# A change to a kernel

A Trainium2 kernel in raw Bass. Each change is traced through the code before it is run; then its result is given, and at the end why.

## The inputs

From the reference program:

~~~python
D_MODEL = 1024
BATCH = 1
SEQ = 128
DEPTH = 1
DEC_BATCH = 1
DEC_SEQ = 1024
PAST_LEN = 128
GRID_W = 64
H_A = 8
DK_A = 128
DV_A = 128
D_QK = H_A * DK_A
D_VA = H_A * DV_A
CHUNK = 64
CONV_K = 4
CONV_PAD_L = 2
D_B = 1024
NB_B = 8
BW_B = D_B // NB_B
LRU_C = 8.0
EPS = 1e-6
OFF_QKV = 2 * D_QK + D_VA
OFF_ZA = OFF_QKV + D_VA
OFF_XB = OFF_ZA + D_B
OFF_ZB = OFF_XB + D_B
IN_COLS = OFF_ZB + 4 * H_A
kernel_name = 'hybrid_gdn_rglru_prefix_diffusion_step'
~~~

The reference program's inputs, by name, type and shape:

~~~text
x_prompt: float32 [1, 128, 1024]
x_sample: float32 [1, 1024, 1024]
state_a_fwd: float32 [1, 1, 8, 128, 128]
state_a_bwd: float32 [1, 1, 8, 128, 128]
state_b_fwd: float32 [1, 1, 1024]
state_b_bwd: float32 [1, 1, 1024]
c: float32 [1, 1024]
c_ctx: float32 [1024]
norm_w: float32 [1, 1024]
w_mod: float32 [1, 1024, 3072]
b_mod: float32 [1, 3072]
w_in: float32 [1, 1024, 6176]
conv_a_w: float32 [1, 4, 3072]
conv_a_b: float32 [1, 3072]
a_log_fwd: float32 [1, 8]
dt_bias_fwd: float32 [1, 8]
a_log_bwd: float32 [1, 8]
dt_bias_bwd: float32 [1, 8]
onorm_a_w: float32 [1, 128]
conv_b_w: float32 [1, 4, 1024]
conv_b_b: float32 [1, 1024]
lru_wa_fwd: float32 [1, 8, 128, 128]
lru_ba_fwd: float32 [1, 1024]
lru_wx_fwd: float32 [1, 8, 128, 128]
lru_bx_fwd: float32 [1, 1024]
lru_lambda_fwd: float32 [1, 1024]
lru_wa_bwd: float32 [1, 8, 128, 128]
lru_ba_bwd: float32 [1, 1024]
lru_wx_bwd: float32 [1, 8, 128, 128]
lru_bx_bwd: float32 [1, 1024]
lru_lambda_bwd: float32 [1, 1024]
w_proj_a: float32 [1, 1024, 1024]
w_proj_b: float32 [1, 1024, 1024]
w_gate: float32 [1, 1024, 2048]
b_gate: float32 [1, 2048]
w_out: float32 [1, 1024, 1024]
final_norm_w: float32 [1024]
~~~

## The kernel

This version passes the check below. Parts that the changes do not touch are left out, as marked.

~~~python
from contextlib import ExitStack
import concourse.bass as bass
import numpy as np
from concourse import mybir
F32 = mybir.dt.float32
F32R = mybir.dt.float32r
ALU = mybir.AluOpType
ACT = mybir.ActivationFunctionType
AX = mybir.AxisListType
P = 128
D = 1024
KT = D // P
H = 8
CTX, LAT = 128, 1024
TOK = CTX + LAT
NT = TOK // P
TG = 3
NG = NT // TG
GW = TG * P
DIRS = 2
NI = NT * DIRS
# ... lines 22 to 24 left out
TAPS, PAD_L = 4, 2
GAP = TAPS - 1
RAW = PAD_L + CTX + GAP + LAT + 1
CONV = RAW - GAP
LAT0 = CTX + GAP
EPS = 1e-6
LRU_C = 8.0
PA_CONV = 0
PA_NORM = 120
PB = 128
PB_LRU = PB
PB_GATE = PB + 88
# ... lines 37 to 40 left out
GR_NEGCUM, GR_EXPCUM = range(2)
HT = H * NT
# ... lines 43 to 49 left out
NM = M_ONE + 1
class Resident:
    def __init__(self, nc, ctx):
        sb = lambda name, shape, dt=F32: ctx.enter_context(nc.sbuf_tensor(name, shape, dt))
        self.ident = sb("ident", [P, P + 1])
        self.par = sb("par", [P, 3 * P])
        with nc.sbuf_tensor("xt", [P, KT, TOK], F32) as self.xt:
            pass
        self.hhi = sb("h_hi", [P, KT, TOK], F32R)
        self.hlo = sb("h_lo", [P, KT, TOK], F32R)
        self.gates = None
        self.rate = sb("lru_rate", [P, 2, DIRS, H])
# ... lines 62 to 64 left out
class Shared:
    def __init__(self, nc, ctx):
        sb = lambda name, shape, dt=F32: ctx.enter_context(nc.sbuf_tensor(name, shape, dt))
        self.wst = sb("w", [P, 2, KT, P])
        self.whi = sb("w_hi", [P, 2, KT, P], F32R)
        self.wlo = sb("w_lo", [P, 2, KT, P], F32R)
        with nc.sbuf_tensor("o_w_hi4", [P, D], F32R) as self.hi4, nc.sbuf_tensor("o_w_lo4", [P, D], F32R) as self.lo4:
# ... lines 72 to 82 left out
    return ap.rearrange("p (j c) -> p j c", c=P)
def split_product(pe, out, hi, lo, rhi, rlo, k, last, stop=True):
# ... lines 85 to 93 stand in the diff
        return act.activation(rows[:, 1, g * GW:(g + 1) * GW], src[:, 0:GW], ACT.Copy)
    if g == 0:
        act.activation(rows[:, 0, PAD_L:PAD_L + CTX], src[:, 0:CTX], ACT.Copy)
# ... lines 97 to 103 left out
def front_stage(nc, R, A, oa, rows, decay_rows, gate_rows, W):
    with ExitStack() as ctx:
# ... lines 106 to 110 left out
        B = 32
        Q = P // B
        BB = B * B
        wst, whi, wlo, dt = W.wst[:, 0], W.whi, W.wlo, W.dt
        R.gates = sb("gates", [P, 5, DIRS, H, NT])
        k2 = sb("d_k", [P, 2, CONV])
        q2 = sb("d_q", [P, CONV])
# ... lines 118 to 123 stand in the diff
        w1 = sb("d_w1", [P, NI, P])
        w2 = sb("d_w2", [P, NI, P])
        kq = sb("d_kq", [P, NI, P])
        with nc.sbuf_tensor("wg_hi", [P, KT, 4 * H], F32R) as wghi, nc.sbuf_tensor("wg_lo", [P, KT, 4 * H], F32R) as wglo:
            pass
        qg = sb("d_qg", [P, DIRS, NT, P])
# ... lines 130 to 141 stand in the diff
        gam = qgf[:, 1184:1328].rearrange("p (d h t) -> p d h t", d=DIRS, h=H)
# ... lines 143 to 152 stand in the diff
        craw = sb("c_cols", [P, 2, KT])
        gain = sb("gain", [P, 2, KT])
        shift = sb("shift", [P, 2, KT])
        ss, ms, rstd = (sb(n, [P, NT]) for n in ("ss", "ms", "rstd"))
        dtb, alog, ea = (sb(n, [P, DIRS, H]) for n in ("dt_bias", "a_log", "exp_a_log"))
        lu, lw, ll, lr = (sb(n, [P, DIRS * H]) for n in ("lam_u", "lam_w", "lam_l", "lam_r"))
# ... lines 159 to 174 left out
        bank = [ctx.enter_context(nc.psum_tensor(f"db{i}", [P, 512], F32)) for i in range(8)]
# ... lines 176 to 180 left out
        row_of = lambda h, c: row[2 if h == H - 1 and c == 3 else (h + (2, 0, 1, 2)[c]) % 3]
        spans = lambda g: ((PAD_L, 0, CTX), (PAD_L + LAT0, CTX, GW)) if g == 0 else ((PAD_L + GAP + g * GW, 0, GW),)
# ... lines 183 to 186 left out
        S = {n: sem("d_" + n) for n in (
            "w_in", "w_hi", "w_lo",  "proj_mm", "proj_out", "clear", "taps", "tap0", "silu", "sq_q", "ssq_mm", "ssq",
            "kt", "ssk", "kn", "ssk4", "nc", "root", "kk", "u", "bf", "bb", "bin", "uz", "x_set", "sol", "t1", "t2",
# ... lines 190 to 197 stand in the diff
        ctx.callback(nc.all_engine_barrier)
        ctx.callback(lambda: nc.clear_and_free_semaphores(sems))
# ... lines 200 to 204 left out
        sources = [
# ... lines 206 to 215 left out
        ]
        small = [(dtb[:, 0, :], bcast("dt_bias_fwd")), (dtb[:, 1, :], bcast("dt_bias_bwd")),
# ... lines 218 to 224 stand in the diff
        PRE, PERW = 3, 4
        X1 = PRE + PERW * (H - 1) + 3
# ... lines 227 to 232 left out
        def low_done(eng, j):
            h, c = divmod(j - PRE, PERW)
            if j == X1:
                eng.wait_ge(S["w_lo"], PRE + 2 * H + 1)
            elif j < PRE or c < 2 or j == 0:
# ... lines 238 to 243 stand in the diff
            return bank[4 + d if level == 1 else (2 + 2 * d + p if level == 2 else 2 * d + p)]
        def mt_bank(n):
            return bank[(0, 1, 3)[n % NG]]
        @block.sync
        def _(sp):
            def load(j):
                if j:
                    low_done(sp, j - 1)
                sp.dma_start(wst[:, :, :], w_in[:, :, column_of[j]:column_of[j] + P]).then_inc(S["w_in"], 16)
            def decay_in(h):
                for d in range(DIRS):
                    src = decay_rows[GR_NEGCUM * DIRS + d, h * NT:(h + 1) * NT, :].rearrange("t p -> (t p)").unsqueeze(0)
                    sp.dma_start(dt[:, d * NT:(d + 1) * NT, :].rearrange("p t c -> p (t c)"),
                                 src.broadcast_to([P, NT * P])).then_inc(S["gr_in"], 16)
            def state_in(h):
                if h:
                    sp.wait_ge(S["ov"], h * STEPS * DIRS)
                for d, name in enumerate(("state_a_fwd", "state_a_bwd")):
                    sp.dma_start(state[:, d, :], A[name][0, 0, h]).then_inc(S["st_in"], 16)
# ... lines 263 to 265 left out
            def x_load(t):
                src = A["x_prompt"][0] if t == 0 else A["x_sample"][0, (t - 1) * P:t * P, :]
# ... lines 268 to 303 stand in the diff
            sp.wait_ge(S["dec_out"], 16)
            decay_in(0)
            def gate_rows_in(ks):
# ... lines 307 to 317 left out
            for h in range(H):
# ... lines 319 to 342 left out
                for d in range(DIRS):
                    src = decay_rows[GR_EXPCUM * DIRS + d, h * NT + 1:(h + 1) * NT, :].rearrange("t p -> (t p)")
# ... lines 345 to 366 left out
        def _(pool):
# ... lines 368 to 371 left out
            for t in range(NT):
                pool.wait_ge(S["x_sq"], t + 1)
                pool.tensor_scalar(ms[:, t:t + 1], ss[:, t:t + 1], 1.0 / D, EPS, ALU.mult, ALU.add).then_inc(S["x_ms"], 1)
                pool.wait_ge(S["x_ms"], t + 1)
                pool.tensor_tensor(rstd[:, t:t + 1], ms[:, t:t + 1], half[:, 0, t:t + 1], ALU.pow
                                   ).then_inc(S["x_rstd"], 1)
            for padded in row:
                pool.memset(padded[:, 0:PAD_L], 0.0)
                pool.memset(padded[:, PAD_L + CTX:PAD_L + CTX + GAP], 0.0)
# ... lines 381 to 388 stand in the diff
                    pool.wait_ge(S["gr_in"], (h + 1) * DIRS * 16)
                    pool.affine_select(out=dt[:, ds_, :], in_=dt[:, ds_, :], compare_op=ALU.is_ge, fill=1e30, base=0,
# ... lines 391 to 401 left out
            def clear_tail(h):
                pool.memset(temp[:, 0:BB].rearrange("p (b n) -> p b n", n=B)[:, :, NI:B], 0.0).then_inc(S["tz"], 1)
# ... lines 404 to 406 left out
            pool.wait_ge(S["x_t"], NT)
# ... lines 408 to 414 stand in the diff
            for h in range(H):
# ... lines 416 to 453 left out
        @block.scalar
# ... lines 455 to 468 stand in the diff
                act.wait_ge(S["proj_mm"], gi + 1)
                evacuate_lru(act, rows, bank[6 + gi % 2], q).then_inc(S["proj_out"], 1)
# ... lines 471 to 497 left out
            def first_tap(h, s):
                dst, c, src = (k2[:, h % 2, :], v2[:, :], q2[:, :])[s], QKV[s], row_of(h - 1, s)
                par = lambda a: R.par[:, PA_CONV + (a * 3 + c) * H + h:PA_CONV + (a * 3 + c) * H + h + 1]
# ... lines 501 to 509 left out
            def silu(h, s):
                act.wait_ge(S["taps"], order(h, s) + 1)
                dst = (k2[:, h % 2, :], v2[:, :], q2[:, :])[s]
                act.activation(dst, dst, ACT.Silu).then_inc(S["silu"], 1)
# ... lines 514 to 521 left out
            def branch_sums(h):
                act.wait_ge(S["ov"], (h + 1) * STEPS * DIRS)
                act.wait_ge(S["o0"], h + 1)
                for t in range(NT):
                    src = kacc[:, 0, :] if t == 0 else bank[(t - 1) // 4][:, (t - 1) % 4 * P:((t - 1) % 4 + 1) * P]
                    act.activation(cb_[:, t * P:(t + 1) * P], src, ACT.Square, accum_out=sso[:, t:t + 1]
                                   ).then_inc(S["osq"], 1)
            def branch_scale(h):
                act.wait_ge(S["ro"], h + 1)
                for t in range(NT):
                    src = kacc[:, 0, :] if t == 0 else bank[(t - 1) // 4][:, (t - 1) % 4 * P:((t - 1) % 4 + 1) * P]
# ... lines 533 to 541 left out
            def normalise(t):
                act.wait_ge(S["x_rstd"], t + 1)
                if t >= 2:
                    act.wait_ge(S["x_t"], t - 1)
                act.activation(xn[t % 2], x[t % NX], ACT.Copy, scale=rstd[:, t:t + 1]).then_inc(S["x_n"], 1)
            for t in range(NT):
                act.wait_ge(S[f"x{t % NX}"], 16 * (t // NX + 1))
                if t:
                    act.wait_ge(S["x_sq"], t)
# ... lines 551 to 575 stand in the diff
            act.wait_ge(S["gates_raw"], 2)
            act.activation(lu[:, :], lr[:, :], ACT.Exp, scale=-1.0).then_inc(S["act_exp"], 1)
            act.wait_ge(S["dve_w"], 2)
            act.activation(gl, gw, ACT.Ln).then_inc(S["act_ln"], 1)
            act.activation(ll[:, :], lw[:, :], ACT.Ln).then_inc(S["act_ln"], 1)
# ... lines 581 to 588 stand in the diff
            act.activation(flat(G_EXPCUM), bank[2][:, 0:NI * H], ACT.Exp).then_inc(S["cum_exp"], 1)
            act.wait_ge(S["cum_mm"], 2)
# ... lines 591 to 601 stand in the diff
            for n in range(NI):
# ... lines 603 to 655 left out
                def first_blocks(ns):
                    for b in range(2):
                        bs = slice(b * B, (b + 1) * B)
                        act.activation(w2[bs, ns, bs], amat[bs, :].rearrange("p (b n) -> p n b", n=B)[:, ns, :], ACT.Copy
                                       ).then_inc(S["w2c"], 1)
# ... lines 661 to 735 left out
        def _(pe):
            ident = R.ident[:, 0:P]
            ones = R.ident[:, P:P + 1]
            def project(j, g, ks=range(KT)):
                gi = j * NG + g
# ... lines 741 to 751 stand in the diff
            def turned(out, src, g):
                for t in range(TG * g, TG * (g + 1)):
                    mm = pe.transpose(out[:, t % TG * P:(t % TG + 1) * P], src(t), ident)
# ... lines 755 to 758 left out
                turned(out, lambda t: kacc[:, t, :], g).then_inc(S["ot"], 1)
# ... lines 760 to 775 stand in the diff
                        mm = pe.transpose(bank[4][:, j * P:(j + 1) * P], rows_in_[:, j, :], ident)
                    mm.then_inc(S["rows_t"], 1)
                if t:
                    pe.wait_ge(S["x_e"], t)
                pe.wait_ge(S["x_n"], t + 1)
                for k in range(KT):
# ... lines 782 to 823 stand in the diff
            tri_at = lambda m: tri[:, m * P:(m + 1) * P]
            sums = ((tri_at(M_TRIU), tri_at(M_TRIL)), (tri_at(M_STRIL), tri_at(M_STRIU)), (ones_, ones_))
            for n, pair in enumerate(sums):
                for d in range(DIRS):
# ... lines 828 to 843 stand in the diff
                key = lambda t: k2[:, h % 2, tile_at(t):tile_at(t) + P]
                query = lambda t: q2[:, tile_at(t):tile_at(t) + P]
                value = lambda t: v2[:, tile_at(t):tile_at(t) + P]
# ... lines 847 to 1004 left out
        def _(dve):
            n_own = [0]
            def link(ins):
                n_own[0] += 1
                ins.then_inc(S["own"], 1)
                dve.wait_ge(S["own"], n_own[0])
# ... lines 1011 to 1027 left out
            def lru_tap(a):
                par = lambda at: R.par[:, PB_LRU + at * H:PB_LRU + at * H + 1]
                if a == 0:
                    dve.wait_ge(S["proj_out"], (block_of(H - 1, 0) + 1) * NG)
                    dve.wait_ge(S["kqt"], H * NG * DIRS)
                    ins = dve.tensor_scalar(W.xc, rows[:, 0, 0:CONV], par(0), par(4), ALU.mult, ALU.add)
                else:
                    dve.wait_ge(S["tap_x"], a)
                    ins = dve.scalar_tensor_tensor(out=W.xc, in0=rows[:, 0, a:a + CONV], scalar=par(a), in1=W.xc,
# ... lines 1037 to 1049 left out
            def low(j):
                dve.wait_ge(S["w_hi"], j + 1)
                dve.tensor_tensor(wlo[:, j % 2], wst[:, :, :], whi[:, j % 2].bitcast(F32),
                                  ALU.subtract).then_inc(S["w_lod"], 1)
# ... lines 1054 to 1057 left out
            link(dve.scalar_tensor_tensor(out=sct[:, :], in0=sct[:, :], scalar=1.0,
                                          in1=craw[:, :, :].rearrange("p a k -> p (a k)"), op0=ALU.add, op1=ALU.mult))
# ... lines 1060 to 1067 stand in the diff
                    dve.tensor_scalar(R.par[:, PB + 40:PB + 72], R.par[:, PB + 40:PB + 72], 0.5, None, ALU.mult)
                    dve.tensor_scalar(R.par[:, B_SCALE:B_SCALE + KT], R.par[:, B_SCALE:B_SCALE + KT], 1.0, None, ALU.add)
                    link(dve.tensor_scalar(R.par[:, PB_GATE:PB_GATE + 16], R.par[:, PB_GATE:PB_GATE + 16], 0.5, None,
                                           ALU.mult))
                dve.wait_ge(S["x_t"], t + 1)
                for half_ in range(2):
# ... lines 1074 to 1092 stand in the diff
                dve.wait_ge(S["h_hi"], k + 1)
                dve.tensor_tensor(R.hlo[:, k, :], hf[:, k % 2, :], R.hhi[:, k, :].bitcast(F32), ALU.subtract
                                  ).then_inc(S["h_lo"], 1)
            for k in range(KT):
                if k >= 2:
                    dve.wait_ge(S["h_lo"], k - 1)
                for a, ts in ((0, slice(0, CTX)), (1, slice(CTX, TOK))):
# ... lines 1100 to 1109 stand in the diff
            for d in range(DIRS):
                ins = dve.tensor_tensor(gx[:, :, d, :], graw[:, :, 2 * d * H:(2 * d + 1) * H],
                                        dtb[:, d, :].unsqueeze(1).broadcast_to([P, NT, H]), ALU.add)
            link(ins)
            gxf = gx.rearrange("p t d h -> p (t d h)")
            lam = R.par[:, PB + 72:PB + 88]
# ... lines 1116 to 1120 left out
            dve.tensor_scalar(gw, gu, 1.0, None, ALU.add).then_inc(S["dve_w"], 1)
            dve.tensor_scalar(lw[:, :], lu[:, :], 1.0, None, ALU.add).then_inc(S["dve_w"], 1)
            link(dve.tensor_scalar(ea[:, :, :], ea[:, :, :], -1.0, None, ALU.mult))
            dve.wait_ge(S["dve_w"], 2)
            def softplus(out, u, w, r, ln, xx, sign):
                link(dve.reciprocal(r, w))
                link(dve.tensor_scalar(out, w, -1.0, None, ALU.add))
                link(dve.tensor_tensor(out, u, out, ALU.subtract))
                link(dve.tensor_tensor(out, out, r, ALU.mult))
                dve.wait_ge(S["act_ln"], 2)
                link(dve.tensor_tensor(out, out, ln, ALU.add))
                link(dve.tensor_scalar(r, xx, sign, 0.0, ALU.mult, ALU.max))
                link(dve.tensor_tensor(out, out, r, ALU.add))
            softplus(gt, gu, gw, gr, gl, gxf, 1.0)
            sp_ = gt.rearrange("p (t d h) -> p t d h", t=NT, d=DIRS)
            for d in range(DIRS):
                ins = dve.tensor_tensor(gam[:, d], sp_[:, :, d, :].rearrange("p t h -> p h t"),
                                        ea[:, d, :].unsqueeze(2).broadcast_to([P, H, NT]), ALU.mult)
            ins.then_inc(S["gates_raw"], 1)
            dve.wait_ge(S["act_th"], DIRS)
# ... lines 1141 to 1152 stand in the diff
                dve.wait_ge(S["ssq_mm"], h + 1)
                dve.tensor_scalar(ssq[:, h % 2, :], bank[5][:, 0:NT], P * EPS, P * EPS * EPS, ALU.mult,
                                  ALU.add).then_inc(S["ssq"], 1)
                dve.wait_ge(S["ssk"], (h + 1) * NT)
                dve.tensor_scalar(ssk4[:, :], ssk[:, :], EPS, None, ALU.add).then_inc(S["ssk4"], 1)
# ... lines 1158 to 1166 left out
                for g in range(NG):
                    dve.wait_ge(S["kk"], h * NG + g + 1)
                    for d in range(DIRS):
                        if g == 0:
                            dve.wait_ge(S["dexp"], h * NI + (d + 1) * NT)
                        for t in range(TG * g, TG * (g + 1)):
                            ins = dve.scalar_tensor_tensor(out=umat[:, d * NT + t, :],
# ... lines 1174 to 1176 left out
                        ins.then_inc(S["u"], 1)
                    if h and g == 1:
                        norms(h - 1)
# ... lines 1180 to 1185 stand in the diff
                    dve.wait_ge(S["w1d"], h * 2)
                for b in range(Q):
                    bs = slice(b * B, (b + 1) * B)
# ... lines 1189 to 1198 left out
                def solve(k):
                    n, m = B - 1 - k, k + 1
                    prod = tmp[:, 0:n * m].rearrange("p (i c) -> p i c", c=m)
                    low_rows = xmat[:, (k + 1) * B:BB].rearrange("p (i c) -> p i c", c=B)[:, :, 0:m]
# ... lines 1203 to 1278 left out
def tail_stage(nc, R, A, oa, ob, gb, gate_rows, rows, W):
    with ExitStack() as ctx:
# ... lines 1281 to 1286 left out
        wst, whi, wlo, xc, gw = W.wst, W.whi, W.wlo, W.xc, W.gw
        with nc.sbuf_tensor("l_tg", [P, 4, CONV], F32) as tg:
# ... lines 1289 to 1315 left out
        bank = [ctx.enter_context(nc.psum_tensor(f"mb{i}", [P, 512], F32)) for i in range(8)]
# ... lines 1317 to 1323 left out
        HALF = D // 2
# ... lines 1325 to 1328 left out
        S = {n: sem("t_" + n) for n in (
            "w_hi", "w_lo", "mm", "x1_mm", "xc_hi", "xc_lo", "gw_hi", "gw_lo", "gate_mm", "gate_t", "taps", "own", "z_t", "z2", "a", "th", "a2",
            "m", "root", "p", "b", "scan", "states", "out", "store", "nb_t", "nb", "nb_out", "xz_out", "gate", "gb_out0", "gb_out1", "gb_in",
             "o_in0", "o_in1", "o_in2", "o_hi", "o_lo", "tile", "fold", "mix", "mix_hi", "mix_lo",
            "gate_in", "half", "x_in0", "x_in1", "o_mm", "scaled", "y", "ss", "ms", "rs", "fin", "store0", "store1", "g_half")}
# ... lines 1334 to 1383 left out
        par = lambda at, i: R.par[:, PB_LRU + at * H + i:PB_LRU + at * H + i + 1]
# ... lines 1385 to 1397 left out
            def load(j):
                if j >= 2:
                    sp.wait_ge(S["w_lo"], j - 1)
                sp.dma_start(wst[:, slot(j), :, :], source(stream[j])).then_inc(S[f"w_in{j % 2}"], 16)
# ... lines 1402 to 1511 left out
            def high(item):
                j = place[item]
                act.wait_ge(S[f"w_in{j % 2}"], 16 * (j // 2 + 1))
                if item == 1:
                    act.wait_ge(S["x1_mm"], 1)
                elif 2 <= item < NB:
                    act.wait_ge(S["mm"], (item - 1) * NG)
                elif item == NB:
                    act.wait_ge(S["store"], 16 * H)
                    act.wait_ge(S["gb_out0"], 16 * KT // 2)
                    act.wait_ge(S["gb_out1"], 16 * KT // 2)
                elif item >= NB + KT - 2:
                    act.wait_ge(S["mm"], (item - KT + 1) * NG)
                act.activation(whi_of(item), wst[:, slot(j)], ACT.Copy).then_inc(S["w_hi"], 1)
            def evac(p, g):
                kind, i = blocks[p]
                act.wait_ge(S["mm"], p * NG + g + 1)
                if kind == "x":
                    if g == 0:
                        act.wait_ge(S["taps"], i - 1)
                    evacuate_lru(act, rows, bank_of(p, g), g).then_inc(S["xz_out"], 1)
                elif kind == "z":
                    if g == 0:
                        act.wait_ge(S["z2"], i)
                    evacuate_lru(act, rows, bank_of(p, g), NG + g).then_inc(S["xz_out"], 1)
                elif kind == "g":
                    br, m = i % 2, i // 2
                    if br and g == 0 and m >= 2:
                        act.wait_ge(S[f"gb_out{m % 2}"], 16 * (m // 2))
                    dst = gst[:, m % 2, tok(g)] if br else mixed[:, m, tok(g)]
                    at = PB_GATE + br * KT + m
                    act.activation(dst, bank_of(p, g)[:, 0:GW], ACT.Tanh, scale=0.5,
                                   bias=R.par[:, at:at + 1]).then_inc(S["gate"], 1)
# ... lines 1545 to 1652 left out
            def project(p):
                pe.wait_ge(S["w_lo"], place[p] + 1)
                groups = [(g, (k,)) for k in range(KT) for g in range(NG)] if p in by_channel else [
                    (g, range(KT)) for g in range(NG)]
                for g, ks in groups:
                    if ks[0] == 0:
                        free(bank_of(p, g))
                    if g == 0 and p in (FIRST_A, FIRST_B):
                        pe.wait_ge(S["o_lo"], (p == FIRST_B) * KT + ks[0] + 1)
                    for k in ks:
                        mm = product(p, g, k)
                    if ks[-1] == KT - 1:
                        mm.then_inc(S["mm"], 1)
                        used[bank_of(p, g).name] = (out_sem(p), out_count(p, g))
                    elif p in (FIRST_A - 1, FIRST_B - 1, NB - 1) and g == NG - 1:
                        mm.then_inc(S["tile"], 1)
# ... lines 1669 to 1716 left out
            def link(ins):
                n_own[0] += 1
                ins.then_inc(S["own"], 1)
                dve.wait_ge(S["own"], n_own[0])
# ... lines 1721 to 1846 left out
def build(nc, A):
# ... lines 1848 to 1850 left out
    decay_rows = nc.dram_tensor("decay_rows", (2 * DIRS, HT, P), F32, kind="Internal").ap()
    gate_rows = nc.dram_tensor("gate_rows", (2, D), F32, kind="Internal").ap()
    with ExitStack() as ctx:
        R = Resident(nc, ctx)
        rows = ctx.enter_context(nc.sbuf_tensor("padded_rows", [P, 2, RAW], F32))
        W = Shared(nc, ctx)
# ... lines 1857 to 1865 left out
def kernel(**inputs):
# ... lines 1867 to 1870 left out
    for name in _INS:
        a = np.ascontiguousarray(inputs[name])
        arrays[f"in_{name}"] = a
        args[name] = nc.dram_tensor(f"in_{name}", a.shape, mybir.dt.from_np(a.dtype), kind="ExternalInput").ap()
    arrays["in_consts"] = constants()
    args["consts"] = nc.dram_tensor("in_consts", (P, NM * P), F32, kind="ExternalInput").ap()
    for name, shape in _OUTS:
        args[name] = nc.dram_tensor(f"out_{name}", shape, F32, kind="ExternalOutput").ap()
# ... lines 1879 to 1881 left out
~~~

## The check

Each version is built for the chip and then run in the instruction-level simulator with its race detector on. The run must end, and the outputs must be finite and agree with the reference within bounds. A version can fail by a data race, a semaphore race, a deadlock, NaN or inf, wrong values, a read of memory that it has not written, or a refusal by the build. The simulator fills memory that was never written with NaN and refuses most reads of bytes that still belong to an earlier tile. The race detector takes semaphore waits and drains, with what follows from them, as order. Queue order serves between TensorE's matmuls and transposes, except in the row-tile case below; on another engine it does not order a compute instruction's write after an earlier compute instruction's read, whatever the distance. It also counts as data races, when nothing orders them, two engines on one PSUM bank and 32-partition quadrant, reads included; two matmuls from different row tiles of one tiling mode into one bank and quadrant; and two Pool instructions in which different Q7 cores both read or both write the same 16 partitions, the cores being counted from each operand's start partition. A wait on an engine's compute instruction covers its earlier compute instructions. Most reads of SBUF or PSUM bytes last written under another tensor's name are refused, padding included.

## Change 1, to the kernel above

~~~diff
--- before.py
+++ after.py
@@ -85,9 +85,6 @@
     pe.matmul(out, hi, rhi, start=(k == 0), stop=False)
     pe.matmul(out, hi, rlo, start=False, stop=False)
     return pe.matmul(out, lo, rhi, start=False, stop=(last and stop))
-def keep_busy(pe, out, ident, n):
-    for _ in range(n):
-        pe.matmul(out, ident, ident, start=True, stop=True)
 def evacuate_lru(act, rows, src, q):
     g = q % NG
     if q >= NG:
@@ -118,6 +115,9 @@
         v2 = sb("d_v", [P, CONV])
         row2 = sb("d_row2", [P, RAW])
         cb_ = sb("d_cb", [P, CONV])
+        with nc.sbuf_tensor("v_w_hi", [P, KT, P], F32R) as vhi, nc.sbuf_tensor("v_w_pad", [P, P], F32), \
+                nc.sbuf_tensor("v_w_lo", [P, KT, P], F32R) as vlo:
+            pass
         kn = sb("d_kn", [P, NT, P])
         vt = sb("d_vt", [P, NT, P])
         umat = sb("d_u", [P, NI, P])
@@ -130,12 +130,12 @@
         flat_of = lambda v: v[:, :, :].rearrange("p t c -> p (t c)")
         hf = flat_of(umat).rearrange("p (a c) -> p a c", a=2)
         xsq = hf[:, 0, 0:D]
-        x = (flat_of(w1)[:, 0:D], flat_of(w1)[:, D:2 * D], flat_of(w2)[:, 0:D])
-        xn = (flat_of(w2)[:, D:2 * D], flat_of(dt)[:, 0:D])
+        x = (flat_of(w1)[:, 0:D], flat_of(w1)[:, D:2 * D], flat_of(w2)[:, 0:D], flat_of(w2)[:, D:2 * D])
+        xn = (flat_of(dt)[:, 0:D], flat_of(dt)[:, D:2 * D])
         wg = flat_of(w1)[:, 2 * D:2 * D + 256].rearrange("p (k n) -> p k n", k=KT)
         kqf = flat_of(kq)
-        tri, ones_, gfeat, dec_rows = (kqf[:, 0:512], kqf[:, 512:640], kqf[0:4 * H, 640:640 + TOK],
-                                       kqf[0:HT, 640 + TOK:NI * P].rearrange("p (a c) -> p a c", a=4))
+        tri, ones_, modrow, dec_rows = (kqf[:, 0:512], kqf[:, 512:640], kqf[0:2, 640:640 + 512],
+                                        kqf[0:HT, 640 + TOK:NI * P].rearrange("p (a c) -> p a c", a=4))
         qgf = qg[:, :, :, :].rearrange("p d t c -> p (d t c)")
         rows_in_ = qgf[:, 512:896].rearrange("p (a c) -> p a c", a=3)
         graw = qgf[:, 896:1184].rearrange("p (t n) -> p t n", t=NT)
@@ -143,10 +143,10 @@
         gx = qgf[:, 1328:1472].rearrange("p (t d h) -> p t d h", t=NT, d=DIRS)
         gu, gw, gl, gr, gt = (qgf[:, 1472 + 144 * i:1616 + 144 * i] for i in range(5))
         temp = W.wst[:, 1].rearrange("p k n -> p (k n)")
-        wmod = (flat_of(kn)[:, 0:D], flat_of(vt)[:, 0:D], temp[:, 0:D], cb_[:, 0:D])
+        wmod = tuple(v[:, 0:D].rearrange("p (k a n) -> p k a n", k=2, a=2) for v in (
+            flat_of(kn), flat_of(vt), temp, cb_, q2, v2, k2[:, 0, :], k2[:, 1, :]))
         wlast = (k2[:, 0, 0:D], v2[:, 0:D], cb_[:, 0:D])
         NL = len(wlast)
-        modrow = k2[0:2, :, :].rearrange("p a c -> p (a c)")
         crow = v2[0:2 * KT, 0:P]
         sc = sb("silu_c", [P, 2, KT])
         sct = sb("silu_c_tanh", [P, 2 * KT])
@@ -190,8 +190,8 @@
             "w1d", "w1p", "w2c", "w2p", "w_lod", "tz", "vt_mm", "vt", "kq_mm", "kqt", "mt", "mt_out", "it", "it_out", "eg_in",
             "qg", "gr_in", "dsel", "dexp", "st_in", "p1", "vnu", "p2", "vk", "vn", "p3", "st", "st0", "ov",
             "consts_in", "rows_in", "small_in", "rows_zero", "c_in", "c_t", "c_done", "sil_c_t", "silu_c", "ident_in", "wm0", "wm1",
-            "wm2", "wm3", "x0", "x1", "x2", "rows_t", "par_done", "mod_k", "mod_row", "mod_t", "mod", "x_sq", "x_ms", "x_rstd", "x_n", "x_t",
-            "x_e", "wg_hi", "wg_lo", "h_f", "h_hi", "h_lo", "g_mm", "g_row", "g_t", "g_copy", "act_exp", "dve_w", "act_ln",
+            "wm2", "wm3", "wm4", "wm5", "wm6", "wm7", "x0", "x1", "x2", "x3", "rows_t", "par_done", "mod_part", "mod_k", "mod_row", "mod_t", "mod", "x_sq", "x_ms", "x_rstd", "x_n", "x_t",
+            "x_e", "wg_hi", "wg_lo", "h_f", "h_hi", "h_lo", "g_mm", "g_copy", "act_exp", "dve_w", "act_ln",
             "act_th", "gates_raw", "beta", "cum_mm", "cum_exp", "dec_t", "dec_copy", "dec_out", "gl_in0", "gl_in1", "gl_in2", "gl_mm",
             "gl_copy", "gl_bias", "gl_row", "gl_out", "o0", "osq", "osum", "ro", "kacc", "z2", "ot", "fin", "own", "tap_x", "xtaps")}
         S["oa_store"], S["st_store"] = W.sems["oa_store"], W.sems["st_store"]
@@ -218,7 +218,7 @@
                  (alog[:, 0, :], bcast("a_log_fwd")), (alog[:, 1, :], bcast("a_log_bwd")),
                  (wg, A["w_in"][0, :, 6 * D:6 * D + 4 * H].rearrange("(k p) n -> p k n", p=P))]
         consts = [(tri, A["consts"][:, 0:M_ID * P]), (ones_, A["consts"][:, M_ONE * P:NM * P])]
-        NW, NX = 4, 3
+        NX, NC, PARTS = 4, KT // 2, 4
         B_SHIFT, B_SCALE = PC + 32, PC + 40
         order = lambda h, s: 3 * h + ((0, 2, 1)[s] if h == 0 else s)
         QKV = (1, 2, 0)
@@ -238,6 +238,8 @@
                 eng.wait_ge(S["w_lo"], j + 1 if j < PRE else PRE + 2 * h + c + 1)
             else:
                 eng.wait_ge(S["w_lod"], 2 * h + c - 1)
+        def proj_bank(gi):
+            return bank[2 + gi if gi < 2 * NG else 1 if gi == 2 * NG else 6 + gi % 2]
         def step_tile(s, d):
             return s if (s == 0 or d == 0) else NT - s
         def back_bank(level, d, p):
@@ -268,36 +270,47 @@
                 if t >= NX:
                     sp.wait_ge(S["x_n"], t - NX + 1)
                 sp.dma_start(x[t % NX], src).then_inc(S[f"x{t % NX}"], 16)
-            def mod_load(n):
-                if n >= NW:
-                    sp.wait_ge(S["mod_k"], n - NW + 1)
-                sp.dma_start(wmod[n % NW], A["w_mod"][0, n // 2 * P:(n // 2 + 1) * P, n % 2 * D:(n % 2 + 1) * D]
-                             ).then_inc(S[f"wm{n % NW}"], 16)
+            def mod_load(c, q):
+                if c >= 2:
+                    sp.wait_ge(S["mod_part"], (c - 2) * PARTS + q + 1)
+                n = c % 2 * PARTS + q
+                src = A["w_mod"][0, 2 * q * P:2 * (q + 1) * P, 0:2 * D].rearrange(
+                    "(k p) (a c n) -> c p k a n", p=P, a=2, c=NC)[c]
+                for k in range(2):
+                    sp.dma_start(wmod[n][:, k], src[:, k]).then_inc(S[f"wm{n}"], 16)
             for a, src in enumerate((A["c_ctx"], A["c"][0])):
                 sp.dma_start(crow[a * KT:(a + 1) * KT, :], src.rearrange("(k p) -> k p", p=P)).then_inc(S["c_in"], 16)
-            x_load(0)
-            x_load(1)
+            for t in range(NX):
+                x_load(t)
             sp.wait_ge(S["rows_zero"], 1)
-            for t in range(NT):
-                if t < KT:
-                    mod_load(2 * t)
-                    mod_load(2 * t + 1)
-                if t + 2 < NT:
-                    x_load(t + 2)
-                if t in (1, 2):
-                    for c, r, src, n in sources[(t - 1) * 9:t * 9]:
-                        sp.dma_start(rows_in_[r:r + n, c, :], src).then_inc(S["rows_in"], 16)
-                elif t == 3:
-                    for dst, src in small:
-                        sp.dma_start(dst, src).then_inc(S["small_in"], 16)
-                elif t == 4:
-                    load(0)
-                elif t == 5:
-                    for dst, src in consts:
-                        sp.dma_start(dst, src).then_inc(S["consts_in"], 16)
-                elif t == 7:
-                    load(1)
+            for c, r, src, n in sources[0:9]:
+                sp.dma_start(rows_in_[r:r + n, c, :], src).then_inc(S["rows_in"], 16)
+            mod_load(0, 0)
+            x_load(4)
+            mod_load(0, 1)
+            for c, r, src, n in sources[9:18]:
+                sp.dma_start(rows_in_[r:r + n, c, :], src).then_inc(S["rows_in"], 16)
+            x_load(5)
+            mod_load(0, 2)
+            for dst, src in small:
+                sp.dma_start(dst, src).then_inc(S["small_in"], 16)
+            x_load(6)
+            mod_load(0, 3)
+            load(0)
+            x_load(7)
+            mod_load(1, 0)
+            x_load(8)
+            mod_load(1, 1)
+            mod_load(1, 2)
+            mod_load(1, 3)
+            load(1)
+            for dst, src in consts:
+                sp.dma_start(dst, src).then_inc(S["consts_in"], 16)
+            for q in range(PARTS):
+                mod_load(2, q)
             load(2)
+            for q in range(PARTS):
+                mod_load(3, q)
             load(3)
             sp.wait_ge(S["dec_copy"], 1)
             sp.dma_start(decay_rows.rearrange("a r p -> r a p"), dec_rows).then_inc(S["dec_out"], 16)
@@ -381,8 +394,8 @@
                 pool.memset(padded[:, RAW - 1:RAW], 0.0).then_inc(S["clear"], 1)
             def low(j):
                 pool.wait_ge(S["w_hi"], j + 1)
-                pool.tensor_tensor(wlo[:, j % 2], wst[:, :, :], whi[:, j % 2].bitcast(F32),
-                                   ALU.subtract).then_inc(S["w_lo"], 1)
+                hi, lo = (vhi[:, :, :], vlo[:, :, :]) if j == 2 else (whi[:, j % 2], wlo[:, j % 2])
+                pool.tensor_tensor(lo, wst[:, :, :], hi.bitcast(F32), ALU.subtract).then_inc(S["w_lo"], 1)
             def select_decays(h):
                 for d in range(DIRS):
                     ds_ = slice(d * NT, (d + 1) * NT)
@@ -408,7 +421,7 @@
             pool.wait_ge(S["wg_lo"], 1)
             pool.memset(w1[:, :, :], 0.0).then_inc(S["clear"], 1)
             pool.memset(w2[:, :, :], 0.0).then_inc(S["clear"], 1)
-            pool.wait_ge(S["mod_k"], 2 * KT)
+            pool.wait_ge(S["mod_k"], NC - 1)
             clear_tail(0)
             low(3)
             select_decays(0)
@@ -455,14 +468,16 @@
         def _(act):
             def high(j):
                 act.wait_ge(S["w_in"], 16 * j + 16)
-                if j >= 2:
+                if j == 2:
+                    act.wait_ge(S["mod_k"], NC - 1)
+                elif j > 2:
                     act.wait_ge(S["proj_mm"], (j - 1) * NG)
-                act.activation(whi[:, j % 2], wst[:, :, :], ACT.Copy).then_inc(S["w_hi"], 1)
+                act.activation(vhi[:, :, :] if j == 2 else whi[:, j % 2], wst[:, :, :], ACT.Copy).then_inc(S["w_hi"], 1)
             def evac(j, g, dst):
                 gi = j * NG + g
                 act.wait_ge(S["proj_mm"], gi + 1)
                 for at, lo, hi in spans(g):
-                    ins = act.activation(dst[:, at:at + hi - lo], bank[6 + gi % 2][:, lo:hi], ACT.Copy)
+                    ins = act.activation(dst[:, at:at + hi - lo], proj_bank(gi)[:, lo:hi], ACT.Copy)
                 ins.then_inc(S["proj_out"], 1)
             def evac_lru(j, g, q):
                 gi = j * NG + g
@@ -551,25 +566,23 @@
                 act.activation(xsq, x[t % NX], ACT.Square, accum_out=ss[:, t:t + 1]).then_inc(S["x_sq"], 1)
                 if t:
                     normalise(t - 1)
+                if t == 7:
+                    high(0)
             normalise(NT - 1)
             act.wait_ge(S["small_in"], 16 * len(small))
             act.activation(wghi[:, :, :], wg, ACT.Copy).then_inc(S["wg_hi"], 1)
-            high(0)
-            high(1)
             act.wait_ge(S["x_sq"], NT)
             for k in range(KT):
+                if k == 1:
+                    high(1)
+                elif k == 7:
+                    high(2)
                 act.wait_ge(S["h_f"], k + 1)
                 act.activation(R.hhi[:, k, :], hf[:, k % 2, :], ACT.Copy).then_inc(S["h_hi"], 1)
-            for g in range(NG):
-                act.wait_ge(S["g_mm"], 1)
-                act.activation(gfeat[:, g * GW:(g + 1) * GW], bank[5 + g][0:4 * H, 0:GW], ACT.Copy).then_inc(S["g_row"], 1)
             act.wait_ge(S["clear"], 5)
-            for g in range(NG):
-                act.wait_ge(S["proj_mm"], g + 1)
-                for at, lo, hi in spans(g):
-                    ins = act.activation(row_of(-1, 0)[:, at:at + hi - lo], bank[2 + g][:, lo:hi], ACT.Copy)
-                ins.then_inc(S["proj_out"], 1)
-            high(2)
+            for j, s in ((0, 0), (1, 2)):
+                for g in range(NG):
+                    evac(j, g, row_of(-1, s))
             act.wait_ge(S["gates_raw"], 1)
             act.activation(gu, gt, ACT.Exp, scale=-1.0).then_inc(S["act_exp"], 1)
             act.activation(ea[:, :, :], alog[:, :, :], ACT.Exp).then_inc(S["act_exp"], 1)
@@ -581,8 +594,6 @@
             for d in range(DIRS):
                 act.activation(R.gates[:, G_BETA, d].rearrange("p h t -> p t h"),
                                graw[:, :, (2 * d + 1) * H:(2 * d + 2) * H], ACT.Tanh, scale=0.5).then_inc(S["act_th"], 1)
-            evac(1, 0, row_of(-1, 2))
-            evac(1, 1, row_of(-1, 2))
             flat = lambda kind: R.gates[:, kind].rearrange("p d h t -> p (d h t)")
             act.wait_ge(S["cum_mm"], 1)
             act.activation(flat(G_NEGCUM), bank[2][:, 0:NI * H], ACT.Copy, scale=-1.0).then_inc(S["cum_exp"], 1)
@@ -591,11 +602,11 @@
             act.activation(flat(G_EXPREST), bank[3][:, 0:NI * H], ACT.Exp).then_inc(S["cum_exp"], 1)
             act.wait_ge(S["cum_mm"], 3)
             act.activation(flat(G_EXPALL), bank[4][:, 0:NI * H], ACT.Exp).then_inc(S["cum_exp"], 1)
-            evac(1, 2, row_of(-1, 2))
+            evac(2, 0, row_of(-1, 1))
+            silu(0, 0)
+            evac(2, 1, row_of(-1, 1))
             high(3)
-            silu(0, 0)
-            for g in range(NG):
-                evac(2, g, row_of(-1, 1))
+            evac(2, 2, row_of(-1, 1))
             silu(0, 2)
             square_q(0)
             act.wait_ge(S["cum_exp"], 4)
@@ -741,11 +752,12 @@
                 if ks[0] == 0:
                     if g == 0:
                         low_done(pe, j)
-                    if gi >= 2:
+                    if gi > 2 * NG:
                         pe.wait_ge(S["proj_out"], gi - 1)
                 ts = slice(g * GW, (g + 1) * GW)
+                hi, lo = (vhi, vlo) if j == 2 else (whi[:, j % 2], wlo[:, j % 2])
                 for k in ks:
-                    mm = split_product(pe, bank[6 + gi % 2][:, 0:GW], whi[:, j % 2, k, :], wlo[:, j % 2, k, :],
+                    mm = split_product(pe, proj_bank(gi)[:, 0:GW], hi[:, k, :], lo[:, k, :],
                                        R.hhi[:, k, ts], R.hlo[:, k, ts], k, k == KT - 1)
                 if ks[-1] == KT - 1:
                     mm.then_inc(S["proj_mm"], 1)
@@ -760,16 +772,27 @@
             pe.wait_ge(S["ident_in"], 16)
             pe.wait_ge(S["c_in"], 32)
             pe.transpose(bank[4][:, 0:2 * KT], crow, R.ident[0:2 * KT, 0:2 * KT]).then_inc(S["c_t"], 1)
-            keep_busy(pe, bank[7][:, 0:P], ident, 9)
             pe.wait_ge(S["silu_c"], 1)
+            def modulation(c, q):
+                n = c % 2 * PARTS + q
+                pe.wait_ge(S[f"wm{n}"], 32 * (c // 2 + 1))
+                if q == 0 and c:
+                    pe.wait_ge(S["mod_row" if c == 1 else "mod"], 1 if c == 1 else 3 * (c - 1))
+                for k in range(2):
+                    mm = pe.matmul(bank[c == 1 and 0 or 1][0:2, :], sc[:, :, 2 * q + k],
+                                   wmod[n][:, k].rearrange("p a n -> p (a n)"), start=(q == 0 and k == 0),
+                                   stop=(q == PARTS - 1 and k == 1))
+                mm.then_inc(S["mod_part"], 1)
+                if q == PARTS - 1:
+                    pe.matmul(bank[4][0:1, 448:449], ident[:, 0:1], ident[:, 0:1], start=True, stop=True
+                              ).then_inc(S["mod_k"], 1)
+            def mod_turned(c):
+                pe.wait_ge(S["mod_row"], c + 1)
+                for i in range(4):
+                    mm = pe.transpose(bank[1][:, 2 * i:2 * i + 2], modrow[:, i * P:(i + 1) * P], R.ident[0:2, 0:2])
+                mm.then_inc(S["mod_t"], 1)
             for t in range(NT):
-                for n in range(2 * t, 2 * t + 2) if t < KT else ():
-                    pe.wait_ge(S[f"wm{n % NW}"], 16 * (n // NW + 1))
-                    for m in range(2):
-                        mm = pe.matmul(bank[n % 2 * 2 + m][0:2, :], sc[:, :, t], wmod[n % NW][:, m * 512:(m + 1) * 512],
-                                       start=(t == 0), stop=(t == KT - 1))
-                    mm.then_inc(S["mod_k"], 1)
-                if t == 6:
+                if t == 5:
                     pe.wait_ge(S["rows_in"], 16 * len(sources))
                     pe.wait_ge(S["c_done"], 1)
                     for j in range(3):
@@ -782,42 +805,51 @@
                     mm = pe.transpose(bank[6 + k // 4][:, (k % 4) * P:(k % 4 + 1) * P], xn[t % 2][:, k * P:(k + 1) * P],
                                       ident)
                 mm.then_inc(S["x_t"], 1)
-            for i in range(2 * KT):
-                if i % 4 == 0:
-                    pe.wait_ge(S["mod_row"], i // 4 + 1)
-                mm = pe.transpose(bank[5][:, 2 * i:2 * i + 2], modrow[:, i * P:(i + 1) * P], R.ident[0:2, 0:2])
-            mm.then_inc(S["mod_t"], 1)
-            keep_busy(pe, bank[0][:, 0:P], ident, 23)
+                if 3 <= t < 7:
+                    modulation(0, t - 3)
+                elif t == 7:
+                    mod_turned(0)
+            for q in range(PARTS):
+                modulation(1, q)
             pe.wait_ge(S["x_e"], NT)
-            pe.wait_ge(S["mod"], 2)
             pe.wait_ge(S["par_done"], 1)
-            low_done(pe, 0)
             pe.wait_ge(S["wg_lo"], 1)
+            pe.wait_ge(S["mod_row"], 2)
+            def first_blocks(k):
+                pe.wait_ge(S["h_hi"], k + 1)
+                for j in range(2):
+                    low_done(pe, j)
+                    for g in range(NG):
+                        ts = slice(g * GW, (g + 1) * GW)
+                        b = proj_bank(j * NG + g)
+                        pe.matmul(b[:, 0:GW], whi[:, j, k, :], R.hhi[:, k, ts], start=(k == 0), stop=False)
+                        pe.matmul(b[:, 0:GW], wlo[:, j, k, :], R.hhi[:, k, ts], start=False, stop=False)
+                pe.wait_ge(S["h_lo"], k + 1)
+                for j in range(2):
+                    for g in range(NG):
+                        ts = slice(g * GW, (g + 1) * GW)
+                        mm = pe.matmul(proj_bank(j * NG + g)[:, 0:GW], whi[:, j, k, :], R.hlo[:, k, ts], start=False,
+                                       stop=(k == KT - 1))
+                        if k == KT - 1:
+                            mm.then_inc(S["proj_mm"], 1)
+                for t in range(NT):
+                    ts = slice(t * P, (t + 1) * P)
+                    at = bank[0][:, t * 4 * H:(t + 1) * 4 * H]
+                    pe.matmul(at, R.hhi[:, k, ts], wghi[:, k, :], start=(k == 0 and t == 0), stop=False,
+                              skip_group_check=True)
+                    pe.matmul(at, R.hhi[:, k, ts], wglo[:, k, :], start=False, stop=False, skip_group_check=True)
+                    mm = pe.matmul(at, R.hlo[:, k, ts], wghi[:, k, :], start=False, stop=(k == KT - 1),
+                                   skip_group_check=True)
+                return mm
             for k in range(KT):
-                pe.wait_ge(S["h_hi"], k + 1)
-                for g in range(NG):
-                    ts = slice(g * GW, (g + 1) * GW)
-                    pe.matmul(bank[2 + g][:, 0:GW], whi[:, 0, k, :], R.hhi[:, k, ts], start=(k == 0), stop=False)
-                    pe.matmul(bank[2 + g][:, 0:GW], wlo[:, 0, k, :], R.hhi[:, k, ts], start=False, stop=False)
-                pe.wait_ge(S["h_lo"], k + 1)
-                for g in range(NG):
-                    ts = slice(g * GW, (g + 1) * GW)
-                    mm = pe.matmul(bank[2 + g][:, 0:GW], whi[:, 0, k, :], R.hlo[:, k, ts], start=False, stop=(k == KT - 1))
-                    if k == KT - 1:
-                        mm.then_inc(S["proj_mm"], 1)
-                for g in range(NG):
-                    ts = slice(g * GW, (g + 1) * GW)
-                    mm = split_product(pe, bank[5 + g][0:4 * H, 0:GW], wghi[:, k, :], wglo[:, k, :], R.hhi[:, k, ts],
-                                       R.hlo[:, k, ts], k, k == KT - 1)
+                mm = first_blocks(k)
+                if k % 2 == 0 and k < KT - 2:
+                    mod_turned(k // 2 + 1)
+                elif k in (1, 3):
+                    for q in range(PARTS):
+                        modulation(k // 2 + 2, q)
             mm.then_inc(S["g_mm"], 1)
-            pe.wait_ge(S["g_row"], NG)
-            project(1, 0)
-            for t in range(NT):
-                mm = pe.transpose(bank[0][:, t * 4 * H:(t + 1) * 4 * H], gfeat[:, t * P:(t + 1) * P],
-                                  R.ident[0:4 * H, 0:4 * H])
-            mm.then_inc(S["g_t"], 1)
-            project(1, 1)
-            project(1, 2)
+            project(2, 0)
             pe.wait_ge(S["consts_in"], 16 * len(consts))
             pe.wait_ge(S["gates_raw"], 3)
             pe.wait_ge(S["proj_out"], NG)
@@ -828,16 +860,15 @@
                     mm = pe.matmul(bank[2 + n][:, d * HT:(d + 1) * HT], pair[d],
                                    gam[:, d].rearrange("p h t -> p (h t)"), start=True, stop=True)
                 mm.then_inc(S["cum_mm"], 1)
-            project(2, 0)
+            project(2, 1)
             pe.wait_ge(S["cum_exp"], 2)
             for a, kind in enumerate((G_NEGCUM, G_EXPCUM)):
                 for d in range(DIRS):
-                    mm = pe.transpose(bank[1][0:HT, (2 * a + d) * P:(2 * a + d + 1) * P],
+                    mm = pe.transpose(bank[5][0:HT, (2 * a + d) * P:(2 * a + d + 1) * P],
                                       R.gates[:, kind, d].rearrange("p h t -> p (h t)"), ident)
             mm.then_inc(S["dec_t"], 1)
-            project(2, 1)
             project(2, 2)
-            keep_busy(pe, bank[5][:, 0:P], ident, 10)
+            pe.wait_ge(S["dec_copy"], 1)
             pe.wait_ge(S["cum_exp"], 4)
             for h in range(H):
                 last = h == H - 1
@@ -1060,8 +1091,25 @@
             dve.tensor_scalar(sc[:, :, :], sct[:, :].rearrange("p (a k) -> p a k", a=2), 0.5, None,
                               ALU.mult).then_inc(S["silu_c"], 1)
             xt = R.xt
+            def mod_rows(c):
+                dve.wait_ge(S["mod_k"], c + 1)
+                if c:
+                    dve.wait_ge(S["mod_t"], c)
+                dve.tensor_copy(modrow, bank[c == 1 and 0 or 1][0:2, :]).then_inc(S["mod_row"], 1)
+            def gains(c):
+                dve.wait_ge(S["mod_t"], c + 1)
+                ks = slice(2 * c, 2 * c + 2)
+                per_k = lambda v: v[:, :, ks].rearrange("p a k -> p k a")
+                par_k = lambda at: R.par[:, at + 2 * c:at + 2 * c + 2].unsqueeze(2).broadcast_to([P, 2, 2])
+                mod_of = lambda i: bank[1][:, 4 * i:4 * i + 4].rearrange("p (k a) -> p k a", a=2)
+                dve.tensor_tensor(per_k(gain), mod_of(1), par_k(B_SCALE), ALU.add).then_inc(S["mod"], 1)
+                dve.tensor_tensor(per_k(shift), mod_of(0), par_k(B_SHIFT), ALU.add).then_inc(S["mod"], 1)
+                dve.wait_ge(S["mod"], 3 * c + 2)
+                dve.tensor_tensor(per_k(gain), per_k(gain), par_k(PA_NORM), ALU.mult).then_inc(S["mod"], 1)
+                dve.wait_ge(S["mod"], 3 * c + 3)
             for t in range(NT):
                 if t == 7:
+                    mod_rows(0)
                     dve.wait_ge(S["rows_t"], 1)
                     dve.tensor_copy(R.par[:, :], bank[4][:, 0:3 * P]).then_inc(S["par_done"], 1)
                     dve.wait_ge(S["par_done"], 1)
@@ -1074,19 +1122,9 @@
                     ins = dve.tensor_copy(xt[:, 4 * half_:4 * half_ + 4, t * P:(t + 1) * P], v3(bank[6 + half_][:, :]))
                 ins.then_inc(S["x_e"], 1)
                 if t == 7:
-                    dve.wait_ge(S["mod_k"], 2 * KT)
-                    for i in range(4):
-                        dve.tensor_copy(modrow[:, i * 512:(i + 1) * 512], bank[i][0:2, :]).then_inc(S["mod_row"], 1)
+                    gains(0)
             dve.wait_ge(S["wg_hi"], 1)
             dve.tensor_tensor(wglo[:, :, :], wg, wghi[:, :, :].bitcast(F32), ALU.subtract).then_inc(S["wg_lo"], 1)
-            dve.wait_ge(S["mod_t"], 1)
-            per_k = lambda v: v.rearrange("p a k -> p k a")
-            par_k = lambda at: R.par[:, at:at + KT].unsqueeze(2).broadcast_to([P, KT, 2])
-            mod_of = lambda i: bank[5][:, 2 * KT * i:2 * KT * (i + 1)].rearrange("p (k a) -> p k a", a=2)
-            dve.tensor_tensor(per_k(gain[:, :, :]), mod_of(1), par_k(B_SCALE), ALU.add).then_inc(S["mod"], 1)
-            dve.tensor_tensor(per_k(shift[:, :, :]), mod_of(0), par_k(B_SHIFT), ALU.add).then_inc(S["mod"], 1)
-            dve.wait_ge(S["mod"], 2)
-            link(dve.tensor_tensor(per_k(gain[:, :, :]), per_k(gain[:, :, :]), par_k(PA_NORM), ALU.mult))
             dve.wait_ge(S["x_e"], NT)
             dve.wait_ge(S["x_sq"], NT)
             def low_rows(k):
@@ -1100,10 +1138,16 @@
                     ins = dve.tensor_scalar(hf[:, k % 2, ts], xt[:, k, ts], gain[:, a, k:k + 1], shift[:, a, k:k + 1],
                                             ALU.mult, ALU.add)
                 ins.then_inc(S["h_f"], 1)
-                if k:
+                if k % 2:
+                    if k == 1:
+                        mod_rows(1)
                     low_rows(k - 1)
-            low_rows(KT - 1)
-            dve.wait_ge(S["g_t"], 1)
+                    low_rows(k)
+                    if k < KT - 1:
+                        if k > 1:
+                            mod_rows(k // 2 + 1)
+                        gains(k // 2 + 1)
+            dve.wait_ge(S["g_mm"], 1)
             dve.tensor_copy(graw.rearrange("p t n -> p (t n)"), bank[0][:, 0:NT * 4 * H]).then_inc(S["g_copy"], 1)
             dve.wait_ge(S["g_copy"], 1)
             dve.wait_ge(S["small_in"], 16 * len(small))
@@ -1141,12 +1185,8 @@
             dve.tensor_scalar(R.gates[:, G_BETA], R.gates[:, G_BETA], 1.0, 0.5, ALU.add, ALU.mult).then_inc(S["beta"], 1)
             conv(0, 0, range(TAPS))
             dve.wait_ge(S["dec_t"], 1)
-            dve.tensor_copy(dec_rows.rearrange("r a p -> r (a p)"), bank[1][0:HT, :]).then_inc(S["dec_copy"], 1)
+            dve.tensor_copy(dec_rows.rearrange("r a p -> r (a p)"), bank[5][0:HT, :]).then_inc(S["dec_copy"], 1)
             conv(0, 2, range(TAPS))
-            softplus(sct[:, :], lu[:, :], lw[:, :], lr[:, :], ll[:, :], lam, -1.0)
-            rate = R.rate[:, :, :, :].rearrange("p s d h -> p s (d h)")
-            dve.tensor_scalar(rate[:, 0], sct[:, :], LRU_C / 2, None, ALU.mult)
-            dve.tensor_scalar(rate[:, 1], sct[:, :], -LRU_C / 2, None, ALU.mult)
             conv(0, 1, range(TAPS))
             for h in range(H):
                 last = h == H - 1
@@ -1180,6 +1220,11 @@
                 for d in range(DIRS):
                     ins = dve.tensor_tensor(nrest[:, d, :], ncol[:, d, :], R.gates[:, G_EXPREST, d, h, :], ALU.mult)
                 link(ins)
+                if h == 0:
+                    softplus(sct[:, :], lu[:, :], lw[:, :], lr[:, :], ll[:, :], lam, -1.0)
+                    rate = R.rate[:, :, :, :].rearrange("p s d h -> p s (d h)")
+                    dve.tensor_scalar(rate[:, 0], sct[:, :], LRU_C / 2, None, ALU.mult)
+                    dve.tensor_scalar(rate[:, 1], sct[:, :], -LRU_C / 2, None, ALU.mult)
                 dve.wait_ge(S["u"], (h + 1) * 2 * NG)
                 if h:
                     dve.wait_ge(S["w1p"], h * 2)
~~~

### Trace

1. Hunks in order.
- `keep_busy` is removed.
- Overlays `v_w_hi`, `v_w_pad` and `v_w_lo` are laid under `kn`/`vt`.
- `x` gets four slots in `w1`/`w2`; `xn` takes both slots in `dt`. `modrow` moves to `kqf[0:2, 640:1152]`, and `wmod` becomes eight slots.
- Semaphores `wm4`..`wm7`, `x3` and `mod_part` come; `g_row` and `g_t` go.
- `proj_bank` is added, and the sync queue is reordered with `mod_load(c, q)`.
- Pool `low` and ACT `high` use `vhi`/`vlo` for j == 2.
- ACT evacuations are reordered.
- PE gets `modulation`, `mod_turned` and `first_blocks`; gate sums go to bank 0 and decay transposes to bank 5.
- DVE gets `mod_rows` and `gains`; the rate computation moves into the h == 0 pass.

2. Weight slices. With q=0, c=0 the source is rows 0:256, columns 0:2048, viewed as c p k a n with n = 256. Each `src[:, k]` is [128, 2, 256], and `wmod[n][:, k]` has the same shape. Two DMAs give 32, and PE waits `32 * (c // 2 + 1)`: 32 for c = 0 and 1, 64 for c = 2 and 3. A reload waits `mod_part >= (c - 2) * PARTS + q + 1`; c=3, q=3 waits 8, the last read of slot 7 by chunk 1. The slots are consistent.

3. Does loading v2 (slot 5, chunk 1) overwrite `crow` before PE transposes it? `mod_load(1, 1)` follows `x_load(8)`, which waits `x_n >= 5`. That is `normalise(4)`, which waited `x_t >= 3`. PE issued `c_t` before those transposes, and matmuls complete in order, so the wait covers it.

4. x slots: `x_load(4)` waits `x_n >= 1`, `x_load(8)` waits 5, and ACT waits `16 * (t // NX + 1)`: 16, 32 and 48 for t = 0, 4, 8. `xn` reuse has `x_t >= t - 1`. `wg` begins at column 2048 of w1, clear of x. These close.

5. `vhi` is 4096 B at kn's start. The 512 B pad puts `vlo` at vt's start (kn is 4608 B). Slots 0 and 1 are last read in chunk 2. `high(2)` waits `mod_k >= NC - 1` = 3, so chunk 2 is done; chunk 3 uses slots 4..7 only. Pool's low(2) follows `w_hi`. `clear_tail(0)` on temp (slot 2) also waits 3. k2[:, 0, :], v2 and q2 are next written by conv on DVE after `mod_rows(3)` waited `mod_k >= 4`. Closed.

6. Modulation banks. The expression is `bank[c == 1 and 0 or 1]`. For c = 0 it is `False or 1`, giving 1. For c = 1 it is `(True and 0) or 1` = `0 or 1`, giving 1 again. Bank 0 is never chosen. `mod_rows` uses the same expression, so it reads the bank that was written; the values travel consistently, but chunk 1 shares bank 1 with the transposes of `mod_turned(0)`.

7. Is that sharing ordered? PE at t=7 runs `mod_turned(0)`: it waits `mod_row >= 1`, transposes into `bank[1][:, 0:8]` and raises `mod_t` to 1. DVE at t=7 raises `x_e` to 8, then calls `gains(0)`, which waits `mod_t >= 1` and reads `bank[1][:, 0:4]` and `[:, 4:8]`. PE at t=8 waits `x_e >= 8`, which is raised before `gains(0)`, and `x_n >= 9`. Then `modulation(1, 0)` waits `wm4 >= 32` and `mod_row >= 1`, the latter already met before `mod_turned(0)`, and its start matmul writes `bank[1][0:2, :]`.

8. Could another chain cover the `gains(0)` reads? `x_n` of 9 comes from ACT's `normalise(8)`, behind Pool `x_rstd` and PE `x_t >= 7`. `wm4` comes from a DMA behind `x_load(7)`. Neither includes a DVE instruction after `gains(0)`. `x_e >= NT` would cover it, but PE executes that wait only after all four `modulation(1, q)` calls. `mod` is not waited on for c = 1. So a TensorE write and VectorE reads of bank 1, quadrant 0, at the same columns, are unordered. The Trainium skill's PSUM page says such simultaneous access raises PSUM_COLLISION rather than stalling, and asks for a semaphore guard by bank and quadrant.

9. Later chunks. `modulation(2, 0)` runs in PE's k=1 pass and waits `mod >= 3`, the count after `gains(0)`. Yet `mod_turned(1)` in the k=0 pass has filled bank 1, and `gains(1)` (counts 4..6) reads it. `first_blocks(1)` waits `h_hi >= 2` and `h_lo >= 2`; DVE's `low_rows(1)` precedes `gains(1)`, so those counts do not cover it. `modulation(3, 0)` waits 6 where `gains(2)` would give 9, the same gap: its k=3 pass needs `h_lo >= 4`, raised by `low_rows(3)` just before `gains(2)`. Two more unordered pairs, independent of the bank expression.

10. Deadlock: PE waits `mod_row >= 2` before k=0; DVE reaches `mod_rows(1)` after two `h_f`, needing only `mod_k >= 2`, already raised. `mod_turned(1)` follows first_blocks(0), which needs `w_lo` 2; ACT's high(1) comes at k=1 after `h_hi` 1. `mod_turned(2)` needs `mod_k` 3 from PE's k=1 pass, and `mod_turned(3)` needs 4 from k=3. No cycle. The semaphore set grows by four; the full count is not printed.

11. Gate sums: one start at k=0, t=0 in bank 0 clears the bank's bits. The remaining disjoint columns overwrite at their first write, since their bits are clear, then accumulate. Columns end at 288. Values hold. Decay transposes use bank 5, formerly block 1 group 0, whose evacuation precedes ACT's later `cum_exp` 2; closed by that wait.

12. Ranking: the earliest certain fault is `modulation(1, 0)` writing bank 1 with no order against `gains(0)`, followed by the two pairs of step 9. The absence of order does not depend on the schedule. The forecast is a report of a data race on PSUM bank 1.

Verdict before the run: it fails with a data race (chance of passing: 4 in 100).

### Result

The version failed with a data race.

~~~text
PsumBankConflict: PSUM bank conflict (core 0): PE WRITE(db1) and the earlier DVE READ(db1) both use PSUM bank 1, partitions 0-31, and nothing orders them: the earlier instruction is DVE instruction #26 and engine PE is only synchronized with DVE instructions through #24.
Prior Instruction I-8692 : DVE TensorTensor out=[dt.float32@shift_set:[[16, 128], [1, 2], [8, 2]]] in=[dt.float32@db1_set:[[512, 128], [1, 4]], dt.float32@par_set+288:[[384, 128], [1, 2], [0, 2]]] op=AluOpType.add  update:S[d_mod]++1
Current Instruction I-3066 :  PE Matmult wait:S[d_mod_row]>=1 out=[dt.float32@db1_set:[[512, 2], [1, 512]]] in=[dt.float32@d_q_set:[[1155, 128], [1, 512]], dt.float32@silu_c_set:[[16, 128], [8, 2]]] start_tensor_calc=True stop_tensor_calc=False tile_size=(128, 32) tile_position=(0, 0) 
  F
~~~

## Trying a fix

Steps 6 to 8: DVE #26 is `gains(0)`'s `shift` read of `db1`; PE, covered through #24, is `modulation(1, 0)`. Repair needs bank 0 for c = 1 and step 9's counts. Separately, the `mod_k` matmul's `start=True` clears bank 4's bits while block 0 accumulates there in chunks 2 and 3.

~~~diff
--- before.py
+++ after.py
@@ -422,5 +422,5 @@
             pool.memset(w1[:, :, :], 0.0).then_inc(S["clear"], 1)
             pool.memset(w2[:, :, :], 0.0).then_inc(S["clear"], 1)
-            pool.wait_ge(S["mod_k"], NC - 1)
+            pool.wait_ge(S["mod_part"], (NC - 1) * PARTS)
             clear_tail(0)
             low(3)
@@ -470,5 +470,5 @@
                 act.wait_ge(S["w_in"], 16 * j + 16)
                 if j == 2:
-                    act.wait_ge(S["mod_k"], NC - 1)
+                    act.wait_ge(S["mod_part"], (NC - 1) * PARTS)
                 elif j > 2:
                     act.wait_ge(S["proj_mm"], (j - 1) * NG)
@@ -778,13 +778,10 @@
                 pe.wait_ge(S[f"wm{n}"], 32 * (c // 2 + 1))
                 if q == 0 and c:
-                    pe.wait_ge(S["mod_row" if c == 1 else "mod"], 1 if c == 1 else 3 * (c - 1))
+                    pe.wait_ge(S["mod_row" if c == 1 else "mod"], 1 if c == 1 else 3 * c)
                 for k in range(2):
-                    mm = pe.matmul(bank[c == 1 and 0 or 1][0:2, :], sc[:, :, 2 * q + k],
+                    mm = pe.matmul(bank[0 if c == 1 else 1][0:2, :], sc[:, :, 2 * q + k],
                                    wmod[n][:, k].rearrange("p a n -> p (a n)"), start=(q == 0 and k == 0),
                                    stop=(q == PARTS - 1 and k == 1))
                 mm.then_inc(S["mod_part"], 1)
-                if q == PARTS - 1:
-                    pe.matmul(bank[4][0:1, 448:449], ident[:, 0:1], ident[:, 0:1], start=True, stop=True
-                              ).then_inc(S["mod_k"], 1)
             def mod_turned(c):
                 pe.wait_ge(S["mod_row"], c + 1)
@@ -1093,8 +1090,8 @@
             xt = R.xt
             def mod_rows(c):
-                dve.wait_ge(S["mod_k"], c + 1)
+                dve.wait_ge(S["mod_part"], (c + 1) * PARTS)
                 if c:
                     dve.wait_ge(S["mod_t"], c)
-                dve.tensor_copy(modrow, bank[c == 1 and 0 or 1][0:2, :]).then_inc(S["mod_row"], 1)
+                dve.tensor_copy(modrow, bank[0 if c == 1 else 1][0:2, :]).then_inc(S["mod_row"], 1)
             def gains(c):
                 dve.wait_ge(S["mod_t"], c + 1)
~~~

Chunk 1 leaves bank 1; its bank 0 read precedes the gate sums by `mod_row` 2. Waits of 6 and 9 cover `gains(1)` and `gains(2)`, which need only earlier `mod_turned` calls, so no cycle forms. `mod_part` 4, 8, 12 and 16 replace `mod_k` 1 to 4, and block 0's sums keep their bits. A left-out line that still waits on `mod_k`, or another hidden fault, is the remaining risk; neither looks likely. Chance of passing: 82 in 100.

The patched version passed the check.

The run confirms that the patched version passes, though it was not run on a chip. The patch cures the race on bank 1: chunk 1 goes to bank 0, and PE now waits for `gains(1)` and `gains(2)` before it reuses bank 1 for chunks 2 and 3. No run tested the later counts or the marker's removal alone. The forecast's "need only earlier `mod_turned` calls" is false: `gains(2)` also follows `mod_rows(2)`, which waits `mod_part` >= 12. `mod_k` stays allocated, now unused in printed lines.

## Why change 1 failed

The deciding rule is that two engines on one bank and 32-partition quadrant must be ordered, here by a semaphore wait or by what follows from one. It stands in the check's text and in the Trainium skill's PSUM page. Before the change the lines were safe by separate banks: modulation used banks 0 to 3 and its transposes bank 5.

A chip can be harmed: on that page a TensorE write meeting a VectorE read raises PSUM_COLLISION and the read can return wrong data. If it ran first, the start matmul would also overwrite, on partitions 0 and 1, the columns that are still to be read.

The trace in hindsight. The verdict was right. Steps 6 to 8 decided it, with the right pair and cause. Step 10 is false where it says "needing only `mod_k >= 2`": `mod_rows(1)` also waits `mod_t` >= 1, already raised by `mod_turned(0)`.

The two later pairs of step 9 follow from the code, but no run showed them alone. The patched version has neither, since it waits `mod` >= 6 and 9.

The trace missed a fault that no run showed alone: for c = 2 and 3 the `mod_k` matmul writes `bank[4][0:1, 448:449]` with `start=True`, while block 0, group 2 accumulates in bank 4. By the PSUM page this clears that group's bits on partitions 0-31, so the next matmul overwrites its partial sums there. The patched version removes that matmul.

To carry over. When modulation chunks and their transposes share PSUM banks, evaluate the bank expression for every chunk and check that the waits before each overwrite cover the last reader. Check also that no marker matmul with `start=True` lands in a bank and quadrant with an open accumulation.
